# A change to a kernel

A Trainium2 kernel in raw Bass. Each change is traced through the code before it is run; then its result is given, and at the end why.

## The inputs

From the reference program:

~~~python
D_MODEL = 1024
BATCH = 1
SEQ = 1024
DEPTH = 2
N_MEM = 256
HEAD_DIM = 64
N_DIL_HEADS = 12
DIL_WIDTH = N_DIL_HEADS * HEAD_DIM
DIL_PATTERNS = ((128, 1), (512, 4), (2048, 16))
BLOCK = 128
N_SGU_GROUPS = 12
SGU_GROUP_DIM = 64
SGU_WIDTH = N_SGU_GROUPS * SGU_GROUP_DIM
CHUNK = 128
N_MEM_HEADS = 4
MEM_WIDTH = N_MEM_HEADS * HEAD_DIM
MIX_WIDTH = DIL_WIDTH + MEM_WIDTH
D_FF = ((-(-8 * D_MODEL // 3) + 255) // 256) * 256
DN_ALPHA = (2 * DEPTH) ** 0.25
DN_BETA = (8 * DEPTH) ** -0.25
N_A = (DEPTH + 1) // 2
N_B = DEPTH // 2
IN_A = 3 * DIL_WIDTH + MEM_WIDTH
IN_B = 2 * SGU_WIDTH + MEM_WIDTH
LN_EPS = 1e-5
kernel_name = "hybrid_dilated_gmlp_memory_deepnorm"
_drawn_inputs = setup_inputs
def setup_inputs(seed: int = 0) -> dict:
    key = jax.random.key(seed)
    ks = jax.random.split(key, 18)
    f32 = jnp.float32
    D = D_MODEL
    def nrm(k, shape, scale):
        return jax.random.normal(k, shape, f32) * scale
    return {
        "x": nrm(ks[0], (BATCH, SEQ, D), 1.0),
        "mem": nrm(ks[1], (BATCH, N_MEM, D), 1.0),
        "a_w_in": nrm(ks[2], (N_A, D, IN_A), D ** -0.5),
        "b_w_in": nrm(ks[3], (N_B, D, IN_B), D ** -0.5),
        "sgu_ln_g": 1.0 + nrm(ks[4], (N_B, SGU_WIDTH), 0.02),
        "sgu_ln_b": nrm(ks[5], (N_B, SGU_WIDTH), 0.02),
        "sgu_w_s": nrm(ks[6], (N_B, N_SGU_GROUPS, CHUNK, CHUNK), CHUNK ** -0.5),
        "sgu_b_s": 1.0 + nrm(ks[7], (N_B, N_SGU_GROUPS, CHUNK), 0.02),
        "w_mem_kv": nrm(ks[8], (DEPTH, D, 2 * MEM_WIDTH), D ** -0.5),
        "w_out": nrm(ks[9], (DEPTH, MIX_WIDTH, D), DN_BETA * MIX_WIDTH ** -0.5),
        "ln_mix_g": 1.0 + nrm(ks[10], (DEPTH, D), 0.02),
        "ln_mix_b": nrm(ks[11], (DEPTH, D), 0.02),
        "w_gate": nrm(ks[12], (DEPTH, D, D_FF), D ** -0.5),
        "w_up": nrm(ks[13], (DEPTH, D, D_FF), D ** -0.5),
        "w_down": nrm(ks[14], (DEPTH, D_FF, D), DN_BETA * D_FF ** -0.5),
        "ln_ffn_g": 1.0 + nrm(ks[15], (DEPTH, D), 0.02),
        "ln_ffn_b": nrm(ks[16], (DEPTH, D), 0.02),
    }
def setup_inputs(seed=0):
    import zlib
    import numpy as np
    out = dict(_drawn_inputs(seed))
    spreads = {}
    factors = {}
    for name, (base, spread) in spreads.items():
        noise = np.random.default_rng([zlib.crc32(name.encode()), seed]).standard_normal(out[name].shape)
        drawn = base * np.exp(spread * noise) if base else spread * noise
        out[name] = __import__('jax').numpy.asarray(drawn.astype(out[name].dtype))
    for name, factor in factors.items():
        out[name] = (out[name] * factor).astype(out[name].dtype)
    return out
~~~

## The kernel

This version passes the check below. Parts that the changes do not touch are left out, as marked.

~~~python
import numpy as np
import concourse.bass as bass
import concourse.mybir as mybir
F32 = mybir.dt.float32
F32R = mybir.dt.float32r
ALU = mybir.AluOpType
ACT = mybir.ActivationFunctionType
P = 128
S = 1024
D = 1024
M = 256
HD = 64
NT = S // P
# ... lines 14 to 43 left out
A_XTH, A_XTL, A_XR = 0, 32 * KB, 64 * KB
A_WH, A_WL, A_RAW = 96 * KB, 120 * KB, 144 * KB
A_MV, A_MO, A_X = 152 * KB, 176 * KB, 184 * KB
# ... lines 47 to 57 left out
def build(nc, a, out):
# ... lines 59 to 62 left out
    def sem(name):
        if name not in sems:
            sems[name] = nc.alloc_semaphore(name)
        return sems[name]
    XTh = at("XTh", [P, KT, S], F32R, A_XTH)
    XTl = at("XTl", [P, KT, S], F32R, A_XTL)
    XR = at("XR", [P, NT, D], F32, A_XR)
# ... lines 70 to 108 left out
    gb = at("gb", [P, 2, D], F32, A_X)
# ... lines 110 to 167 left out
    mv = small("mv", [P, NT, 2])
    rstd = small("rstd", [P, NT])
# ... lines 170 to 240 left out
    def split(pool, u, before=None, dst=None):
        slot, turn = slot_of(u), u % RS
        high, low = (Wh[:, slot, :], Wl[:, slot, :]) if dst is None else dst
        before = user_before(u) if before is None else before
        pool.wait_ge(raw_landed[turn], 16 * (u // RS + 1))
        if before is not None:
            pool.wait_ge(*(before if isinstance(before, tuple) else used(before)))
        nc.gpsimd.tensor_tensor(high, raw[:, turn, :], zcol[:, 0:1].to_broadcast([P, UNIT]),
                                ALU.add).then_inc(high_done, 1)
        pool.wait_ge(high_done, u + 1)
        nc.gpsimd.tensor_tensor(low, raw[:, turn, :], high.bitcast(F32), ALU.subtract).then_inc(split_done, 1)
# ... lines 252 to 259 left out
    def down_low_pool(pool, L, j):
        u = U_FFN[L] + 4 + j
        pool.wait_ge(high_done, u + 1)
        nc.gpsimd.tensor_tensor(Wdl[j][:, :], raw[:, u % RS, :], Wdh[j][:, :].bitcast(F32),
                                ALU.subtract).then_inc(split_done, 1)
    def split_values(pool, j):
# ... lines 266 to 268 left out
        nc.gpsimd.tensor_tensor(VEh[:, j, :], x, zcol[:, 0:1].to_broadcast([P, UNIT]), ALU.add).then_inc(high_done, 1)
        pool.wait_ge(high_done, u + 1)
        for part, (lo, hi) in zip(VEl, ((0, 512), (512, 768), (768, UNIT))):
            ins = nc.gpsimd.tensor_tensor(part[:, j, :], x[:, lo:hi], VEh[:, j, lo:hi].bitcast(F32), ALU.subtract)
# ... lines 273 to 337 left out
    def probs_free(g, n):
# ... lines 339 to 342 left out
        elif g == NMP and n < 4:
# ... lines 344 to 348 left out
    def at_(name, value=None):
        s = sem(f"att_{name}")
        return s if value is None else (s, value)
# ... lines 352 to 412 left out
    def plan(g, i):
# ... lines 414 to 417 left out
        elif g == 1:
            fills = [spread("q", 2, 0, 1, (4, 4)), spread("k", 2, 0, 3, (4, 4)), spread("v", 2, 0, 5, (4, 4)),
                     spread("turn", 2, 0, 7, (8,)), spread("q", 2, 1, 7, (8,))]
        elif g >= 8:
# ... lines 422 to 446 left out
    def leads(L):
# ... lines 448 to 451 left out
        for q, (g, x) in enumerate(steps):
            its = [j for j, (g2, i) in enumerate(seq) if g2 == g and items(kind_of(g))[i][0] == x]
            while done < len(steps) and done - q <= (1 if steps[done] == (8, 4) else LEAD[kind_of(steps[done][0])]):
# ... lines 455 to 458 left out
                elif not soon[its[0]]:
# ... lines 460 to 491 left out
    def fill_pe(pe, steps):
        for what, g, h, k0, k1 in steps:
            if what == "turn":
                v_turn_pe(pe, g, h)
            elif what == "vp":
                if k1 > k0:
                    vfill_pe(pe, g, k0, k1)
            elif k1 > k0:
# ... lines 500 to 667 left out
    def evacuate_act(act, steps):
        for what, g, h, k0, k1 in steps:
            if what == "turn":
                v_high_act(act, g, h)
            elif what == "vp":
                if k1 == KT:
                    vfill_act(act, g)
            elif what == "take":
                q_act(act, g, h)
            elif (what, g) != ("q", 9) and k1 == KT:
# ... lines 678 to 692 left out
    def rden_act(act, g, c):
        C = 4 * g + c
        act.wait_ge(*at_("inverse", C + 1))
# ... lines 696 to 731 left out
    def q_dve(dve, g, h):
        bf = buf(g)
        cs = slice(h * 512, h * 512 + 512)
        for hd in range(2):
            dve.wait_ge(*at_("q_high", 2 * rank(g, "q", h) + hd + 1))
            nc.vector.scalar_tensor_tensor(bf.Ql[hd][own(hd), cs], bank(proj_bank(g, "q", h))[own(hd), :], QSCALE,
                                           bf.Qh[own(hd), hd, cs].bitcast(F32), ALU.mult,
                                           ALU.subtract).then_inc(at_("q_low"), 1)
    def k_dve(dve, g, h):
        n = proj_cols(g, "k")
        for hd in range(2):
            K = buf(g).K(g, hd, h)
            dve.wait_ge(*at_("k_high", 2 * rank(g, "k", h) + hd + 1))
            nc.vector.tensor_tensor(K[other(hd), 0:n], bank(proj_bank(g, "k", h), n)[own(hd), :],
                                    K[own(hd), 0:n].bitcast(F32), ALU.subtract).then_inc(at_("k_low"), 1)
    def v_dve(dve, g, h):
# ... lines 748 to 752 left out
        for hd in range(2):
            ins = nc.vector.tensor_tensor(Vs[:, t:t + m, hd, other(hd)], src[:, :, hd, :],
                                          Vs[:, t:t + m, hd, own(hd)].bitcast(F32), ALU.subtract)
        ins.then_inc(at_("v_low"), 1)
    BEHIND = [("q", 1, 0), ("q", 1, 1), ("k", 1, 0), ("k", 9, 0)]
    def evacuate_dve(dve, steps, behind=False):
        for what, g, h, k0, k1 in steps:
# ... lines 760 to 763 left out
            elif what == "take":
                q_dve(dve, g, h)
            elif k1 == KT and what not in ("v", "vp") and (what, g) != ("q", 9):
                {"q": q_dve, "k": k_dve}[what](dve, g, h)
    def logits_dve(dve, g, n):
# ... lines 769 to 780 left out
        nc.vector.tensor_tensor_reduce(probs_of(g, n, 0, w), bank(u % SU, w), bias, -1.0, 3e38, ALU.add, ALU.min,
                                       mneg[:, n:n + 1]).then_inc(at_("logits"), 1)
    def pt_low_dve(dve, g, i):
# ... lines 784 to 787 left out
        nc.vector.tensor_tensor(PTl[:, b:b + n, :], bank(4 + gi % 2, n * P).rearrange("p (k q) -> p k q", q=P),
                                PTh[:, b:b + n, :].bitcast(F32), ALU.subtract).then_inc(at_("pt_low"), 1)
    def rden_dve(dve, g, c):
# ... lines 791 to 794 left out
        nc.vector.reciprocal(rden[:, 0:4], den[:, 4 * c:4 * c + 4]).then_inc(at_("inverse"), 1)
    def halves_dve(dve, g, c):
# ... lines 797 to 800 left out
        for hd in range(2):
            ins = nc.vector.tensor_tensor(Os[own(hd), :], bank(6 + C % 2, 256, 256 * hd)[own(hd), :], Ob[own(hd), :],
                                          ALU.add)
        ins.then_inc(at_("summed"), 1)
    def mix_dve(dve, g, c):
# ... lines 806 to 811 left out
        nc.vector.tensor_tensor(dst, bank(6 + C % 2, 256), Os[:, :], ALU.mult).then_inc(at_("mixed"), 1)
# ... lines 813 to 856 left out
    def turn_pe(pe, g, t, src, nk=KT, bb=0, after=None):
        if t >= 2:
            pe.wait_ge(*g("xt_low", t - 1 if after is None else after))
# ... lines 860 to 871 left out
    def turn_dve(dve, g, t, nk=KT, bb=0, high=XTh, low=XTl):
        dve.wait_ge(*g("xt_high", t + 1))
        nc.vector.tensor_tensor(low[:, 0:nk, t * P:(t + 1) * P], turned(t, nk, bb),
                                high[:, 0:nk, t * P:(t + 1) * P].bitcast(F32), ALU.subtract).then_inc(g("xt_low"), 1)
    def first_unit(g, c):
        return UNITS_BEFORE_LAST if g in gf and isinstance(c, int) and c == LAST else 16 * c
    def acc_bank(g, c, n):
        if isinstance(c, int) and c == 0 and n < 4 and g in go:
            return n if g is go[1] else (2, 3, 0, 1)[n]
        return 4 + n % 4
    def acc_pe(pe, g, c, u, lhs, rhs, ready, after=None, tiles=range(NT), halves=range(2)):
        pe.wait_ge(split_done, u + len(rhs))
        for t in tiles:
            ready(t)
            for h in halves:
                n = 2 * t + h
                if not (isinstance(c, int) and c * 16 + n < (8 if g in go else 4)):
                    pe.wait_ge(*g("added", first_unit(g, c) + n - 3 + g.credit))
                for k, (rh, rl) in enumerate(rhs):
                    lh, ll = lhs(k, t)
                    mm = three(bank(acc_bank(g, c, n)), lh, ll, rh[:, h * 512:(h + 1) * 512],
                               rl[:, h * 512:(h + 1) * 512], k == 0, k == len(rhs) - 1)
                mm.then_inc(g("product"), 1)
            if after:
                after(t)
    def acc_dve(dve, g, c, t, scaled=None, halves=range(2)):
        for h in halves:
            n = 2 * t + h
            dve.wait_ge(*g("product", first_unit(g, c) + n + 1))
            x = XR[:, t, h * 512:(h + 1) * 512]
            if scaled:
                nc.vector.scalar_tensor_tensor(x, x, scaled, bank(acc_bank(g, c, n)), ALU.mult,
                                               ALU.add).then_inc(g("added"), 1)
            else:
                nc.vector.tensor_tensor(x, x, bank(4 + n % 4), ALU.add).then_inc(g("added"), 1)
    def row_bank(g, j):
        if j < KT and g is gf[0]:
            return 4 + j % 4, (j - 4 if j >= 4 else None)
        if j < KT:
            return (j, None) if j < 4 else (2 + j % 2, j - 2)
        return 4 + (j + 2) % 4, (j - 4 if j >= KT + 4 else None)
    def row_turn(pe, g, j, c):
        h, k = j // KT, j % KT
        if k == 0:
            pe.wait_ge(*g("normed", 4 * h + 4))
        if j == KT or (j == 0 and g is gf[0]):
            pe.wait_ge(*g("added", first_unit(g, c) + 8 * (h + 1 if g is gf[0] else 2) + g.credit))
        b, before = row_bank(g, j)
        if before is not None:
            pe.wait_ge(*row_read(g, before))
        for i in range(4):
            mm = nc.tensor.transpose(bank(b, P, i * P), XR[:, 4 * h + i, k * P:(k + 1) * P], ident[:, :])
        mm.then_inc(g("row_turned"), 1)
    def norm_pe_after(pe, g, c):
        def after(t):
            for j in {5: range(4), 7: (4, 5)}.get(t, ()):
                row_turn(pe, g, j, c)
        return after
    def xt_unit(x, j):
        return x[:, j % KT, 512 * (j // KT):512 * (j // KT) + 512]
    def row_read(g, j):
        return g("odd_high" if j % 2 else "even_high", j // 2 + 1)
    def row_f32(g, j):
        return XF[j][:, :] if g in go else fbuf[:, j % 3, :]
    def row_act(act, g, j):
        act.wait_ge(*g("row_turned", j + 1))
        if j == 0:
            act.wait_ge(*g("col_landed", 32))
        if j >= 3 and g not in go:
            act.wait_ge(*g("xt_low", j - 2))
        k = j % KT
        nc.scalar.activation(row_f32(g, j), bank(row_bank(g, j)[0]), ACT.Identity, bias=gcol[:, 1, k:k + 1],
                             scale=gcol[:, 0, k:k + 1]).then_inc(g("affine"), 1)
        if j % 2:
            nc.scalar.activation(xt_unit(XTh, j), bank(row_bank(g, j)[0]), ACT.Identity, bias=gcol[:, 1, k:k + 1],
                                 scale=gcol[:, 0, k:k + 1]).then_inc(g("odd_high"), 1)
    def row_dve(dve, g, j):
        k = j % KT
        if j % 2 == 0:
            dve.wait_ge(*g("affine", j + 1))
            nc.vector.tensor_scalar(xt_unit(XTh, j), bank(row_bank(g, j)[0]), gcol[:, 0, k:k + 1], gcol[:, 1, k:k + 1],
                                    ALU.mult, ALU.add).then_inc(g("even_high"), 1)
# ... lines 954 to 960 stand in the diff
            return sem("final_dve"), FINAL.index(("shift", t)) + 1
        n = t if g is not gf[1] else sum(q not in DVE_SHIFT for q in range(t))
        return g("shifted", n + 1)
    def stats_dve(dve, g, c, t, halves=range(2)):
        for h in halves:
            dve.wait_ge(*g("added", first_unit(g, c) + 2 * t + h + 1 + g.credit))
            nc.vector.bn_stats(st[:, t, h, :], XR[:, t, h * 512:(h + 1) * 512]).then_inc(g("partial"), 1)
        if 1 not in halves:
            return
        dve.wait_ge(*g("partial", 2 * t + 2))
        nc.vector.bn_aggr(mv[:, t, :], st[:, t, 0:2, :].rearrange("p a b -> p (a b)")).then_inc(g("stats"), 1)
# ... lines 972 to 977 stand in the diff
    def norm_dve(dve, g, c, tiles):
        for t in tiles:
            acc_dve(dve, g, c, t, halves=range(1))
            if t > tiles[0]:
                rstd_dve(dve, g, t - 1)
# ... lines 983 to 989 stand in the diff
        for j in range(2):
            row_dve(dve, g, j)
        acc_dve(dve, g, c, 6)
        for j in range(2, 4):
            row_dve(dve, g, j)
        stats_dve(dve, g, c, 5)
        acc_dve(dve, g, c, 7)
        rstd_dve(dve, g, 5)
        for j in range(4, KT):
            row_dve(dve, g, j)
        stats_dve(dve, g, c, 6)
        stats_dve(dve, g, c, 7)
        rstd_dve(dve, g, 6)
        rstd_dve(dve, g, 7)
# ... lines 1004 to 1013 stand in the diff
    def root_act(act, g, t):
        act.wait_ge(*g("stats", t + 1))
        nc.scalar.activation(rstd[:, t:t + 1], mv[:, t, 1:2], ACT.Sqrt, bias=eps[:, 0:1]).then_inc(g("root"), 1)
    def normalise_act(act, g, t):
        act.wait_ge(*g("rstd", t + 1))
        nc.scalar.activation(XR[:, t, :], XR[:, t, :], ACT.Identity, bias=nmr[:, t:t + 1],
                             scale=rstd[:, t:t + 1]).then_inc(g("normed"), 1)
    def norm_act(act, g, tiles):
        for t in tiles:
            if t > tiles[0]:
                normalise_act(act, g, t - 1)
            root_act(act, g, t)
        normalise_act(act, g, tiles[-1])
    def out_norm_act(act, g):
        norm_act(act, g, range(5))
        for j in range(4):
            row_act(act, g, j)
        root_act(act, g, 5)
        for j in range(4, 6):
            row_act(act, g, j)
        normalise_act(act, g, 5)
        for j in range(6, KT):
            row_act(act, g, j)
        root_act(act, g, 6)
        root_act(act, g, 7)
        normalise_act(act, g, 6)
        normalise_act(act, g, 7)
    def norm_pool(pool, g, tiles, done=0, last=False):
        pool.wait_ge(*g("gb_landed", 32))
        gain, shift = (g_mem[:, 0, :], b_mem[:, 0, :]) if g is gf[0] else (gb[:, 0, :], gb[:, 1, :])
        for n, t in enumerate(tiles, done):
            if last:
                pool.wait_ge(*g("normed", t + 1))
                if t in DVE_GAIN:
                    continue
            else:
                pool.wait_ge(*g("row_turned", KT * (t // 4 + 1)))
            nc.gpsimd.tensor_tensor(XR[:, t, :], XR[:, t, :], gain, ALU.mult).then_inc(g("gained"), 1)
            if last and t in DVE_SHIFT:
                continue
            pool.wait_ge(*g("gained", n + 1))
            nc.gpsimd.tensor_tensor(XR[:, t, :], XR[:, t, :], shift, ALU.add).then_inc(g("shifted"), 1)
    def gains_pool(pool, g, tiles):
        pool.wait_ge(*g("gb_landed", 32))
        for t in tiles:
            for h in range(2):
                x = XR[:, t, h * 512:h * 512 + 512]
                nc.gpsimd.tensor_tensor(x, x, gb[:, 0, h * 512:h * 512 + 512], ALU.mult).then_inc(g("gained"), 1)
    def shifts_pool(pool, L, halves):
        pool.wait_ge(*go[L]("gb_scaled", 1))
        for n in halves:
            t, h = n // 2, n % 2
            pool.wait_ge(*gf[L]("added", 2 * t + 2 + gf[L].credit))
            x = XR[:, t, h * 512:h * 512 + 512]
            nc.gpsimd.tensor_tensor(x, x, gb[:, 1, h * 512:h * 512 + 512], ALU.add).then_inc(go[L]("shifted"), 1)
    def shifts_dve(dve, L, halves):
        dve.wait_ge(*go[L]("gb_scaled", 1))
        for n in halves:
            t, h = n // 2, n % 2
            dve.wait_ge(*gf[L]("added", 2 * t + 2 + gf[L].credit))
            x = XR[:, t, h * 512:h * 512 + 512]
            nc.vector.tensor_tensor(x, x, gb[:, 1, h * 512:h * 512 + 512], ALU.add).then_inc(go[L]("shifted"), 1)
    def load_cols(eng, g, gain, shift):
        with nc.allow_non_contiguous_dma(reason="1024 gains and shifts, once"):
            for i, w in enumerate((gain, shift)):
                eng.dma_start(gcol[:, i, :], w.rearrange("(k p) -> p k", p=P)).then_inc(g("col_landed"), 16)
    def load_row(eng, g, w, dst):
        n = w.shape[0]
        eng.dma_start(dst, w.rearrange("(a n) -> a n", a=1).to_broadcast([P, n])).then_inc(g("gb_landed"), 16)
    def load_gb(eng, g, gain, shift, dst):
        load_row(eng, g, gain, dst[:, 0, :])
        load_row(eng, g, shift, dst[:, 1, :])
    class Names:
        def __init__(self, phase, rises=(), layer=0, credit=0):
            self.phase, self.rises, self.layer, self.credit = phase, dict(rises), layer, credit
        def __call__(self, name, value=None):
            s = sem(f"{self.phase}_{name}")
            return s if value is None else (s, value + self.layer * self.rises.get(name, 0))
    NORM = {"row_turned": 2 * KT, "affine": 2 * KT, "odd_high": KT, "even_high": KT, "xt_low": 2 * KT, "stats": NT, "root": NT, "partial": 2 * NT, "inverse": NT,
            "rstd": NT, "normed": NT, "gained": NT, "shifted": NT, "gb_landed": 32,
            "col_landed": 32, "gb_scaled": 1}
    OUT = {**NORM, "gained": 2 * NT, "shifted": 2 * NT, "product": 16 * len(OUT_PARTS[0]), "added": 16 * len(OUT_PARTS[0])}
    MUL = {"prod": 7 * NS, "low": 7 * NS, "high": 7 * NS, "sum": 4 * NS, "tmp": 3 * NS, "comb": 3 * NS,
           "silu": 2 * NS, "gated": 2 * NS, "left_high": 8 * NP, "left_made": 11 * NP,
           "right_high": 7 * NP, "right_made": 11 * NP, "row0_landed": 16 * NP, "row1_landed": 16 * NP,
           "gate0_landed": 16 * NS, "gate1_landed": 16 * NS, "up_landed": 16 * NS,
           "t_high": 16, "t_low": 16, "t_raw": 16, "half": 4, "kept": 4, "joined": 6}
    FFN = {**NORM, "product": UNITS_OF_FFN, "added": UNITS_OF_FFN,
           **{x: 4 * NCONV for x in ("gate", "up", "silu", "gated", "hid_high", "hid_low")}}
    gi = Names("in")
    gm = [Names("memory", {"xt_turned": 2, "xt_high": 2, "xt_low": 2}, L) for L in range(2)]
    go = [Names("out", OUT, L) for L in range(2)]
    gf = [Names("ffn", FFN, L, 4) for L in range(2)]
    gs = [Names("mul", MUL, L) for L in range(2)]
    def ffn_slots(L):
        return [slot_of(U_FFN[L] + j) for j in range(6)]
    def ffn_pe(pe, L, c, first, last):
        g = gf[L]
        sl = ffn_slots(L)
        u = U_FFN[L] + c * 6
        start = 0
        down = [(Wdh[k], Wdl[k]) for k in range(2)] if first else [(Wh[:, q, :], Wl[:, q, :]) for q in sl[4:6]]
        def ready(t):
            if t % 4 == 0:
                pe.wait_ge(*g("hid_low", c * 4 + 2 * (t // 4) + 2 + 2))
        def products(tiles, after=None):
            acc_pe(pe, g, LAST if last else 0, u + 4,
                   lambda k, t: (hidh[:, k, t * P:(t + 1) * P], hidl[:, k, t * P:(t + 1) * P]), down, ready, after, tiles)
        def halves(units):
            for k in range(2):
                pe.wait_ge(*g("hid_low", c * 4 + 3 + k + 2))
                for n in units:
                    t, h = n // 2, n % 2
                    if k == 0:
                        pe.wait_ge(*g("added", UNITS_BEFORE_LAST + n - 3 + g.credit))
                    mm = three(bank(4 + n % 4), hidh[:, k, t * P:(t + 1) * P], hidl[:, k, t * P:(t + 1) * P],
                               down[k][0][:, h * 512:(h + 1) * 512], down[k][1][:, h * 512:(h + 1) * 512],
                               k == 0, k == 1)
# ... lines 1132 to 1226 left out
    def ffn_gated(dve, L, c, i):
# ... lines 1228 to 1235 left out
        nc.vector.tensor_tensor(hid[:, i % 2, :], silu[:, i % 2, :], up, ALU.mult).then_inc(g("gated"), 1)
    def ffn_low(dve, L, c, i):
# ... lines 1238 to 1240 left out
        nc.vector.tensor_tensor(hidl[:, m, h * 512:(h + 1) * 512], hid[:, i % 2, :],
                                hidh[:, m, h * 512:(h + 1) * 512].bitcast(F32),
                                ALU.subtract).then_inc(g("hid_low"), 1)
# ... lines 1244 to 1259 left out
    def t_raw_dve(dve, L, n, k):
        g = gs[L]
        if n == 3:
            dve.wait_ge(*go[L]("affine", 2 * KT))
            dve.wait_ge(*go[L]("xt_low", 2 * KT))
            dst, x, y, op = XF[12 + k], XF[12 + k], XF[8 + k], ALU.subtract
        elif n == 1:
            dve.wait_ge(*g("t_raw", t_raw(3, k)))
            dst, x, y, op = XF[8 + k], XF[8 + k], XF[k], ALU.subtract
        elif n == 2:
            dve.wait_ge(*g("t_raw", t_raw(1, k)))
            dst, x, y, op = XF[k], XF[12 + k], XF[k], ALU.add
        else:
            dve.wait_ge(*g("t_raw", t_raw(2, k)))
            dst, x, y, op = XF[4 + k], XF[4 + k], XF[k], ALU.subtract
# ... lines 1275 to 1289 left out
    def t_dve(dve, L, n, k):
        high, low = right(n)(k)
        dve.wait_ge(*gs[L]("t_high", t_done(n, k)))
        nc.vector.tensor_tensor(low, t_source(n, k), high.bitcast(F32), ALU.subtract).then_inc(gs[L]("t_low"), 1)
# ... lines 1294 to 1296 left out
    def join_dve(dve, L, m, j):
# ... lines 1298 to 1300 left out
        nc.vector.tensor_tensor(x, x, bank(2 * m + j), ALU.add).then_inc(gs[L]("joined"), 1)
# ... lines 1302 to 1333 left out
    def tile_pe(pe, L, p, j, first=False, second=False):
# ... lines 1335 to 1343 left out
        elif j:
            pe.wait_ge(*g("gated", 2 * s - 1))
        elif second:
# ... lines 1347 to 1389 left out
    def high_act(act, L, s, w, first=False):
# ... lines 1391 to 1397 left out
        elif first and w < 5:
            act.wait_ge(*g("t_low", t_done(3, 3)))
        elif not (first and w < 5):
# ... lines 1401 to 1412 left out
    def apart_dve(dve, L, j):
# ... lines 1414 to 1416 left out
        nc.vector.tensor_tensor(bank(apart(j)), tmp[2][:, :], bank(apart(j)), ALU.add).then_inc(g("joined"), 1)
# ... lines 1418 to 1424 left out
    def left_act(act, L, p, n, first=False):
# ... lines 1426 to 1432 left out
        elif n != "S2" and first:
            if n == "A11":
                act.wait_ge(*gf[L]("product", EARLY))
        elif n != "S2":
# ... lines 1437 to 1445 left out
    def right_act(act, L, p, d, first=False):
# ... lines 1447 to 1449 left out
        elif d == 2:
# ... lines 1451 to 1533 left out
    def low_pool(pool, L, s, w):
        pool.wait_ge(*gs[L]("high", 7 * s + W_HIGH[w]))
        nc.gpsimd.tensor_tensor(Rl[(w - 1) % 4][:, :], source(w), Rh[(w - 1) % 4][:, :].bitcast(F32),
                                ALU.subtract).then_inc(gs[L]("low"), 1)
    def sum_pool(pool, L, s, n):
        g = gs[L]
        gate, up = raw[:, 0, :], raw[:, 1, :]
        if n == 1:
            pool.wait_ge(*g("up_landed", 16 * s + 16))
            dst, x, y, op = S1[:, :], up[:, 0:512], up[:, 512:1024], ALU.add
        elif n == 3:
            pool.wait_ge(*g("gate0_landed", 16 * s + 16))
            pool.wait_ge(*g("sum", 4 * s + 1))
            dst, x, y, op = up[:, 0:512], gate[:, 0:512], up[:, 0:512], ALU.subtract
        elif n == 2:
            pool.wait_ge(*g("low", 7 * s + W_LOW[1]))
            pool.wait_ge(*g("sum", 4 * s + 2))
            dst, x, y, op = gate[:, 0:512], S1[:, :], gate[:, 0:512], ALU.subtract
        else:
            pool.wait_ge(*g("low", 7 * s + W_LOW[2]))
            pool.wait_ge(*g("sum", 4 * s + 3))
            dst, x, y, op = gate[:, 512:1024], gate[:, 512:1024], gate[:, 0:512], ALU.subtract
        nc.gpsimd.tensor_tensor(dst, x, y, op).then_inc(g("sum"), 1)
    def right_sum_pool(pool, L, p, n):
# ... lines 1558 to 1561 left out
        elif n == 2:
# ... lines 1563 to 1565 left out
        elif n == 3:
# ... lines 1567 to 1571 left out
        nc.gpsimd.tensor_tensor(dst, x, y, ALU.subtract).then_inc(g("right_made"), 1)
    def right_low_pool(pool, L, p, d):
        pool.wait_ge(*gs[L]("right_high", right_high(p, d)))
        nc.gpsimd.tensor_tensor(DRl[:, (d - 1) % 2, :], right_source(d), DRh[:, (d - 1) % 2, :].bitcast(F32),
                                ALU.subtract).then_inc(gs[L]("right_made"), 1)
# ... lines 1577 to 1664 left out
    def comb_dve(dve, L, s, i):
# ... lines 1666 to 1670 left out
        nc.vector.tensor_tensor(dst, src, bank((1, 2, 2)[i]), ALU.add).then_inc(g("comb"), 1)
    def mul_gated(dve, L, p, j, i, first=False):
# ... lines 1673 to 1678 left out
        elif first:
# ... lines 1680 to 1685 left out
        elif (j, i) == (1, 0) and first:
# ... lines 1687 to 1690 left out
        nc.vector.tensor_tensor(dst, tmp[i][:, :], up, ALU.mult).then_inc(g("gated"), 1)
    def left_sum_dve(dve, L, p, n, first=False):
        g = gs[L]
        a22 = left_source("A22", first)
        if n == "S3":
            dve.wait_ge(*g("left_made", left_made(p, "A11")))
            dst, x, y, op = bank(3), bank(3), early[:, :], ALU.subtract
        elif n == "S1":
            dve.wait_ge(*g("left_high", left_high(p, "A22")))
            dst, x, y, op = early[:, :], early[:, :], a22, ALU.add
        elif n == "S2":
            dve.wait_ge(*g("left_high", left_high(p, "S3 kept")))
            dst, x, y, op = late[:, :], a22, late[:, :], ALU.subtract
        else:
            dve.wait_ge(*g("left_made", left_made(p, "A12")))
            dst, x, y, op = bank(3), bank(3), late[:, :], ALU.subtract
        nc.vector.tensor_tensor(dst, x, y, op).then_inc(g("left_made"), 1)
    def left_low_dve(dve, L, p, n, first=False):
        dve.wait_ge(*gs[L]("left_high", left_high(p, "S3 kept" if n == "S3" else n)))
        nc.vector.tensor_tensor(DLl[n][:, :], left_source(n, first), DLh[n][:, :].bitcast(F32),
                                ALU.subtract).then_inc(gs[L]("left_made"), 1)
    def down_dve(dve, L, p, d, units=range(4)):
        _, row, half = DOWN[d]
        for i in units:
            dve.wait_ge(*gf[L]("product", DOWNS * p + EARLY + 4 * (d - 1) + i + 1))
            x = XR[:, 4 * row + i, 512 * half:512 * half + 512]
            nc.vector.tensor_tensor(x, x, bank(4 + i), ALU.add).then_inc(gf[L]("added"), 1)
# ... lines 1718 to 1802 left out
    def out_pe(pe, L, c, tiles, halves=range(2)):
# ... lines 1804 to 1817 left out
        acc_pe(pe, go[L], c, U_OUT[L] + ks[0], lambda i, t: out_lhs(ks[i], t), [out_rhs(L, k) for k in ks], ready,
               after=norm_pe_after(pe, go[L], c) if c == CLOSE[L] else None, tiles=tiles, halves=halves)
# ... lines 1820 to 1831 left out
    def wide_pe(pe, g, n, k0=0, k1=KT):
        j, t = n // NT, n % NT
        units = VUNITS if g is gvp else range(U_U, U_U + 6)
        if t == 0:
            pe.wait_ge(split_done, units[2 * j + 1] + 1)
        if g is gvp and n < NV + 4:
# ... lines 1838 to 1841 left out
        elif g is gvp:
            pe.wait_ge(*value_gelu(n - 4))
        elif n >= 4:
# ... lines 1845 to 1871 left out
    def sgu_pe(pe):
# ... lines 1873 to 1884 left out
        for n in range(3 * NT):
# ... lines 1886 to 1894 left out
            elif n in MIX_AT:
# ... lines 1896 to 1905 left out
    def sgu_act(act):
# ... lines 1907 to 1909 left out
        for n in range(NV, 3 * NT):
# ... lines 1911 to 1923 left out
            if n >= 2 * NT and n % 4 == 3:
                t0 = n % NT - 3
                act.wait_ge(*gsg("stats", t0 + 4))
                nc.scalar.activation(rstd[:, t0:t0 + 4], mv[:, t0:t0 + 4, 1], ACT.Sqrt,
# ... lines 1928 to 1934 left out
        act.wait_ge(*gsg("normed", 4))
        for q in range(4, NT):
            nc.scalar.activation(value_rows(q), value_rows(q), ACT.Identity, bias=nmr[:, q:q + 1],
                                 scale=rstd[:, q:q + 1]).then_inc(gsg("normed"), 1)
# ... lines 1939 to 1954 left out
        load_gb(act, go[1], a["ln_mix_g"][1], a["ln_mix_b"][1], gb)
# ... lines 1956 to 1965 left out
    def sgu_dve(dve):
        for n in range(3 * NT):
# ... lines 1968 to 1970 left out
            if n == 16:
                dve.wait_ge(*gsg("ws_high", 1))
                nc.vector.tensor_tensor(WSl[:, :, :], ps[:, 2048:2048 + NG * P].rearrange("p (g t) -> p g t", t=P),
                                        WSh[:, :, :].bitcast(F32), ALU.subtract).then_inc(gsg("ws_low"), 1)
            if j == 2:
                dve.wait_ge(*gsg("partial", n + 1))
                nc.vector.bn_aggr(mv[:, t, :], st[:, t, :, :].rearrange("p a b -> p (a b)")).then_inc(gsg("stats"), 1)
                if t % 4 == 3:
                    t0 = t - 3
                    dve.wait_ge(*gsg("root", t // 4 + 1))
                    nc.vector.reciprocal(rstd[:, t0:t0 + 4], rstd[:, t0:t0 + 4]).then_inc(gsg("rstd"), 1)
                    dve.wait_ge(*gsg("rstd", t // 4 + 1))
                    dve.wait_ge(*gsg("gb_landed", 32))
                    if t0:
                        nc.vector.scalar_tensor_tensor(nmr[:, t0:t0 + 4], mv[:, t0:t0 + 4, 0], -1.0, rstd[:, t0:t0 + 4],
                                                       ALU.mult, ALU.mult).then_inc(gsg("nmr"), 1)
                    for q in range(t0, t0 + 4):
                        if t0 == 0:
                            nc.vector.tensor_scalar(value_rows(q), value_rows(q), mv[:, q, 0:1], rstd[:, q:q + 1],
                                                    ALU.subtract, ALU.mult).then_inc(gsg("normed"), 1)
                        dve.wait_ge(*gsg("normed", q + 1))
                        nc.vector.tensor_tensor(value_rows(q), value_rows(q), over(0), ALU.mult).then_inc(gsg("gained"), 1)
                        if t0:
                            dve.wait_ge(*gsg("gained", q + 1))
                            nc.vector.tensor_tensor(value_rows(q), value_rows(q), over(1),
                                                    ALU.add).then_inc(gsg("shifted_late"), 1)
        dve.wait_ge(*gsg("bs_landed", 16))
        def gate(i):
            dve.wait_ge(*gsg("spatial", i + 1))
            nc.vector.tensor_scalar(head(i), bank(4 + i % 4).rearrange("p (t c) -> p t c", c=HD),
                                    bst[:, i:i + 1], None, ALU.add).then_inc(gsg("gate"), 1)
        def gated(n):
            dve.wait_ge(*gup("gelu", n + 1))
            dve.wait_ge(*gsg("gate", 4 * (n // NT) + 4))
            nc.vector.tensor_tensor(channels(n), channels(n), ub[:, n % 2, :], ALU.mult).then_inc(gup("gated"), 1)
        for n in sorted(MIX_AT):
            for i in MIX_AT[n]:
                dve.wait_ge(*gsg("v_high", i + 1))
                nc.vector.tensor_tensor(VSl[:, i % 2, :, :], head(i),
                                        VSh[:, i % 2, :, :].bitcast(F32), ALU.subtract).then_inc(gsg("v_low"), 1)
# ... lines 2011 to 2020 left out
        def turn(t):
# ... lines 2022 to 2024 left out
            nc.vector.tensor_tensor(XTl[:, 6:8, ts], MO[:, :, ts], XTh[:, 6:8, ts].bitcast(F32),
                                    ALU.subtract).then_inc(gup("mo_low"), 1)
# ... lines 2027 to 2036 left out
    def sgu_pool(pool):
        for t in range(NT // 2):
            pool.wait_ge(*gsg("gained", t + 1))
            nc.gpsimd.tensor_tensor(value_rows(t), value_rows(t), over(1), ALU.add).then_inc(gsg("shifted"), 1)
# ... lines 2041 to 2050 left out
    def _(sp):
# ... lines 2052 to 2073 left out
        def out_units(L):
            for k in range(KT):
                if L == 0 and k == 5:
                    for i in range(4):
# ... lines 2078 to 2081 left out
                        sp.dma_start(XR[:, 2 * i:2 * i + 2, :],
# ... lines 2083 to 2157 left out
        for t in range(NT):
            sp.wait_ge(*shifted(gf[1], t))
            sp.dma_start(out[0, t * P:(t + 1) * P, :], XR[:, t, :]).then_inc(sem("stored"), 16)
        sp.wait_ge(sem("stored"), 16 * NT)
    @block.gpsimd
    def _(pool):
        nc.gpsimd.memset(zcol[:, :], 0.0).then_inc(sem("zcol_set"), 1)
        pool.wait_ge(sem("zcol_set"), 1)
        def mix_pool(pool, i):
# ... lines 2167 to 2175 left out
            nc.gpsimd.tensor_tensor(XTh[:, j, :], src, zcol[:, 0:1].to_broadcast([P, S]), ALU.add
                                    ).then_inc(sem("mix_high"), 1)
            pool.wait_ge(sem("mix_high"), i + 1)
            nc.gpsimd.tensor_tensor(XTl[:, j, :], src, XTh[:, j, :].bitcast(F32), ALU.subtract
# ... lines 2180 to 2234 left out
        norm_pool(pool, gf[1], range(NT), last=True)
    @block.tensor
    def _(pe):
        pe.wait_ge(sem("const_landed"), 16)
        def turn_x(t):
            if t in X_FROM:
                pe.wait_ge(sem(f"x_landed{X_FROM.index(t)}"), 16)
            turn_pe(pe, gi, t, columns(XR[:, t, :]), bb=x_banks(t), after=X_AFTER[t])
# ... lines 2243 to 2299 left out
    def _(act):
# ... lines 2301 to 2304 left out
        for i in range(X_PARTS):
            act.dma_start(XR[:, X_FROM[i]:X_FROM[i + 1], :],
                          a["x"][0, P * X_FROM[i]:P * X_FROM[i + 1], :].rearrange("(t p) d -> p t d", p=P)
                          ).then_inc(sem(f"x_landed{i}"), 16)
        for t in range(2):
            turn_act(act, gm[0], t, bb=4, high=memTh)
        for t in range(2):
            turn_act(act, gi, t, bb=x_banks(t))
        k_act(act, 0, 0)
        for t in range(2, 6):
            turn_act(act, gi, t, bb=x_banks(t))
        q_act(act, 0, 0)
        turn_act(act, gi, 6, bb=x_banks(6))
        for L in range(2):
            attention_act(act, L)
            if L == 0:
                act.wait_ge(*at_("mixed", 32))
                nc.scalar.activation(XTh[:, NDP - 1, :], mixL[:, :], ACT.Copy).then_inc(sem("last_high"), 1)
                load_gb(act, go[0], a["ln_mix_g"][0], a["ln_mix_b"][0], gb)
            else:
                sgu_act(act)
            load_cols(act, go[L], a["ln_mix_g"][L], a["ln_mix_b"][L])
            out_norm_act(act, go[L])
            act.wait_ge(*go[L]("gb_landed", 32))
            nc.scalar.activation(gb[:, 1, :], gb[:, 1, :], ACT.Copy, scale=ALPHA).then_inc(go[L]("gb_scaled"), 1)
            def sums_act(i):
                if i == 1:
                    for j in range(2):
                        down_high_act(act, L, j)
                if i != 2:
                    return
                for k in range(4):
                    t_act(act, L, 2, k)
            ffn_first(lambda j: row_act(act, go[L], j), lambda i: ffn_silu(act, L, 0, i), lambda i: ffn_high(act, L, 0, i),
                      sums_act)
            load_cols(act, gf[L], a["ln_ffn_g"][L], a["ln_ffn_b"][L]) if L == 0 else None
            high_act(act, L, 0, 1, first=True)
            for j in range(4, len(T_ORDER)):
                if j == 12:
                    high_act(act, L, 0, 4, first=True)
                    high_act(act, L, 0, 3, first=True)
                t_act(act, L, *T_ORDER[j])
                if j == 5:
                    high_act(act, L, 0, 2, first=True)
            pair_act(act, L, 0, first=True)
            with act.Fori(1, NP - 1) as p:
                pair_act(act, L, p)
            pair_act(act, L, NP - 1, last=True)
            pair_last_act(act, L)
            act.wait_ge(*gf[L]("product", UNITS_BEFORE_LAST))
            if L == 0:
                act.wait_ge(sem("mix_low"), KT - 1)
                act.wait_ge(sem("last_low"), 1)
                for t in range(2):
                    act.dma_start(memraw[:, 1 - t, :], mem[:, t, :]).then_inc(sem("mem_landed1"), 16)
            else:
                load_gb(act, gf[1], a["ln_ffn_g"][1], a["ln_ffn_b"][1], gb)
            ffn_silu(act, L, 1, 2)
            norm_act(act, gf[L], range(4))
            ffn_high(act, L, 1, 2)
            if L == 0:
                for j in range(KT):
                    row_act(act, gf[0], j)
                nc.scalar.activation(warm[:, :], zcol[:, :], ACT.Silu)
            ffn_silu(act, L, 1, 3)
            ffn_high(act, L, 1, 3)
            if L == 0:
                act.wait_ge(*gf[0]("hid_low", 4 * NCONV + 2))
                load_row(act, gf[0], a["ln_ffn_b"][0], b_mem[:, 0, :])
                q_act(act, 8, 0)
                norm_act(act, gf[0], range(4, NT - 1))
                act.wait_ge(*gf[0]("product", UNITS_OF_FFN))
                turn_act(act, gm[1], 0, bb=1, high=memTh)
                root_act(act, gf[0], NT - 1)
                normalise_act(act, gf[0], NT - 1)
                turn_act(act, gm[1], 1, bb=2, high=memTh)
                for j in range(KT, 2 * KT):
                    row_act(act, gf[0], j)
                    if j == KT + 3:
                        k_act(act, 8, 0)
                    if j == KT + 5:
# ... lines 2386 to 2392 stand in the diff
            nc.vector.memset(Buf0.Ql[0][HD:P, :].bitcast(F32), 0.0).then_inc(at_("cleared"), 1)
            nc.vector.memset(Buf0.Ql[1][0:HD, :].bitcast(F32), 0.0).then_inc(at_("cleared"), 1)
        nc.vector.memset(eps[:, :], EPS).then_inc(sem("eps_set"), 1)
        for pt in (PTh, PTl):
            nc.vector.memset(pt[:, 0, :].bitcast(F32), 0.0).then_inc(at_("cleared"), 1)
        for t in range(2):
            turn_dve(dve, gm[0], t, bb=4, high=memTh, low=memTl)
        for t in range(2):
            turn_dve(dve, gi, t, bb=x_banks(t))
        k_dve(dve, 0, 0)
        for t in range(2, 6):
            turn_dve(dve, gi, t, bb=x_banks(t))
            if t == 3:
                clear_queries()
        dve.wait_ge(*at_("cleared", 4))
        q_dve(dve, 0, 0)
        for L in range(2):
            attention_dve(dve, L)
            if L == 0:
                out_dve(dve, 1)
                dve.wait_ge(sem("last_high"), 1)
                nc.vector.tensor_tensor(XTl[:, NDP - 1, :], mixL[:, :], XTh[:, NDP - 1, :].bitcast(F32),
                                        ALU.subtract).then_inc(sem("last_low"), 1)
            else:
                sgu_dve(dve)
            for c in range(CLOSE[L]):
                for t in range(2 if (L, c) == (0, 0) else 0, NT):
                    if (L, c) == (0, 0):
                        out_dve(dve, t)
                    else:
                        acc_dve(dve, go[L], c, t, ALPHA if c == 0 else None)
            if L == 0:
                dve.sem_inc(gf[L]("gated"), 2)
                dve.sem_inc(gf[L]("hid_low"), 2)
                dve.sem_inc(gf[L]("added"), 4)
            out_norm_dve(dve, go[L], CLOSE[L])
            def sums_dve(i):
                if i == 1:
                    for n, k in T_RAW:
                        t_raw_dve(dve, L, n, k)
                if i == 2:
                    for k in range(3):
                        t_dve(dve, L, 2, k)
                if i == 3:
                    t_dve(dve, L, 2, 3)
            ffn_first(lambda j: row_dve(dve, go[L], j), lambda i: ffn_gated(dve, L, 0, i),
                      lambda i: ffn_low(dve, L, 0, i), sums_dve)
            for t in range(NT):
                dve.wait_ge(*go[L]("gained", 2 * t + 2))
                acc_dve(dve, gf[L], 0, t, ALPHA)
                t_dve(dve, L, *T_ORDER[4 + t])
            for n, k in T_ORDER[12:14]:
                t_dve(dve, L, n, k)
            pair_dve(dve, L, 0, first=True)
            with dve.Fori(1, NP - 1) as p:
                pair_dve(dve, L, p)
            pair_dve(dve, L, NP - 1)
            pair_last_dve(dve, L)
            norm_dve(dve, gf[L], LAST, range(4))
            join_dve(dve, L, 0, 1)
            ffn_gated(dve, L, 1, 2)
            if L == 0:
                for j in range(4):
                    row_dve(dve, gf[0], j)
                ffn_low(dve, 0, 1, 2)
                for j in range(4, KT):
                    row_dve(dve, gf[0], j)
            else:
                ffn_low(dve, 1, 1, 2)
                for q in range(3):
                    final_dve(dve, q)
            join_dve(dve, L, 1, 0)
            join_dve(dve, L, 1, 1)
            ffn_gated(dve, L, 1, 3)
            ffn_low(dve, L, 1, 3)
# ... lines 2468 to 2475 stand in the diff
                    turn_dve(dve, gm[1], t, bb=1 + t, high=memTh, low=memTl)
                for j in range(KT, 2 * KT):
                    row_dve(dve, gf[0], j)
                    if j == KT + 5:
                        dve.wait_ge(*at_("cleared_again", 2))
                        q_dve(dve, 8, 0)
                    if j == KT + 3:
                        k_dve(dve, 8, 0)
                v_dve(dve, 8, 0)
    block.__exit__(None, None, None)
_INS = ["x", "mem", "a_w_in", "b_w_in", "sgu_ln_g", "sgu_ln_b", "sgu_w_s", "sgu_b_s", "w_mem_kv", "w_out",
        "ln_mix_g", "ln_mix_b", "w_gate", "w_up", "w_down", "ln_ffn_g", "ln_ffn_b"]
def kernel(**inputs):
    import concourse.bacc as bacc
    from concourse.bass_utils import run_bass_kernel_spmd
    nc = bacc.Bacc("TRN2", target_bir_lowering=False, num_devices=1, dynamic_dma_scratch_size=SCRATCH)
    arrays = {n: np.ascontiguousarray(inputs[n]) for n in _INS}
    arrays.update(zip(("c_bias", "c_ident"), tables()))
    a = {n: nc.dram_tensor(f"in_{n}", v.shape, mybir.dt.from_np(v.dtype), kind="ExternalInput").ap()
         for n, v in arrays.items()}
    out = nc.dram_tensor("out_0", (1, S, D), F32, kind="ExternalOutput").ap()
    build(nc, a, out)
    r = run_bass_kernel_spmd(nc, [{f"in_{n}": v for n, v in arrays.items()}], core_ids=[0])
    return r.results[0]["out_0"]
~~~

## The check

Each version is built for the chip and then run in the instruction-level simulator with its race detector on. The run must end, and the outputs must be finite and agree with the reference within bounds. A version can fail by a data race, a semaphore race, a deadlock, NaN or inf, wrong values, a read of memory that it has not written, or a refusal by the build. The simulator fills memory that was never written with NaN and refuses most reads of bytes that still belong to an earlier tile.

## Change 1, to the kernel above

~~~diff
--- before.py
+++ after.py
@@ -954,7 +954,7 @@
         dve.wait_ge(*row_read(g, j))
         nc.vector.tensor_tensor(xt_unit(XTl, j), row_f32(g, j), xt_unit(XTh, j).bitcast(F32),
                                 ALU.subtract).then_inc(g("xt_low"), 1)
-    DVE_GAIN, DVE_SHIFT = (6, 7), (1, 3, 5, 6, 7)
+    DVE_GAIN, DVE_SHIFT = (6, 7), (1, 3, 6, 7)
     FINAL = [(what, t) for t in DVE_SHIFT for what in ("gain", "shift") if what == "shift" or t in DVE_GAIN]
     def shifted(g, t):
         if g is gf[1] and t in DVE_SHIFT:
@@ -972,6 +972,8 @@
     def rstd_dve(dve, g, t):
         dve.wait_ge(*g("root", t + 1))
         nc.vector.reciprocal(rstd[:, t:t + 1], rstd[:, t:t + 1]).then_inc(g("inverse"), 1)
+        if g is gf[1] and t in DVE_GAIN:
+            return
         dve.wait_ge(*g("inverse", t + 1))
         nc.vector.tensor_scalar(nmr[:, t:t + 1], mv[:, t, 0:1], rstd[:, t:t + 1], -1.0, ALU.mult,
                                 ALU.mult).then_inc(g("rstd"), 1)
@@ -983,7 +985,8 @@
             stats_dve(dve, g, c, t, halves=range(1))
             acc_dve(dve, g, c, t, halves=range(1, 2))
             stats_dve(dve, g, c, t, halves=range(1, 2))
-        rstd_dve(dve, g, tiles[-1])
+        if not (g is gf[1] and tiles[-1] in DVE_GAIN):
+            rstd_dve(dve, g, tiles[-1])
     def out_norm_dve(dve, g, c):
         norm_dve(dve, g, c, range(5))
         acc_dve(dve, g, c, 5)
@@ -1004,10 +1007,15 @@
     def final_dve(dve, q):
         g = gf[1]
         if q in DVE_GAIN:
-            dve.wait_ge(*g("normed", q + 1))
-            nc.vector.tensor_tensor(XR[:, q, :], XR[:, q, :], gb[:, 0, :], ALU.mult).then_inc(sem("final_dve"), 1)
+            dve.wait_ge(*g("stats", q + 1))
+            nc.vector.scalar_tensor_tensor(XR[:, q, :], XR[:, q, :], mv[:, q, 0:1], gb[:, 0, :], ALU.subtract,
+                                           ALU.mult).then_inc(sem("final_dve"), 1)
             dve.wait_ge(sem("final_dve"), FINAL.index(("gain", q)) + 1)
-        elif q in DVE_SHIFT:
+            dve.wait_ge(*g("inverse", q + 1))
+            nc.vector.scalar_tensor_tensor(XR[:, q, :], XR[:, q, :], rstd[:, q:q + 1], gb[:, 1, :], ALU.mult,
+                                           ALU.add).then_inc(sem("final_dve"), 1)
+            return
+        if q in DVE_SHIFT:
             dve.wait_ge(*g("gained", q + 1))
         if q in DVE_SHIFT:
             nc.vector.tensor_tensor(XR[:, q, :], XR[:, q, :], gb[:, 1, :], ALU.add).then_inc(sem("final_dve"), 1)
@@ -2386,7 +2394,9 @@
                         v_act(act, 8, 0)
                 v_high_act(act, 8, 0)
             else:
-                norm_act(act, gf[1], range(4, NT))
+                norm_act(act, gf[1], range(4, 6))
+                for t in DVE_GAIN:
+                    root_act(act, gf[1], t)
     @block.vector
     def _(dve):
         def clear_queries():
@@ -2468,8 +2478,9 @@
             if L == 1:
                 final_dve(dve, 3)
                 norm_dve(dve, gf[1], LAST, range(4, NT))
-                for q in range(4, NT):
-                    final_dve(dve, q)
+                final_dve(dve, 6)
+                rstd_dve(dve, gf[1], NT - 1)
+                final_dve(dve, 7)
             else:
                 norm_dve(dve, gf[0], LAST, range(4, NT))
                 for t in range(2):
~~~

### Trace

1. The diff, hunk by hunk.
- Hunk 1: `DVE_SHIFT` loses tile 5. This touches `FINAL`, `shifted`, `norm_pool`, and the counts of `final_dve` and `ffn_shifted`.
- Hunk 2: `rstd_dve` returns after the reciprocal for `gf[1]`, tiles 6 and 7. No `nmr` write and no `ffn_rstd` increment for them.
- Hunk 3: `norm_dve` skips its closing `rstd_dve` when the group is `gf[1]` and the last tile is 6 or 7.
- Hunk 4: `final_dve` for tiles 6 and 7 becomes two `scalar_tensor_tensor` on `XR[:, q, :]`, reading `mv`, `rstd`, `gb`. They wait on `stats`, `final_dve`, `inverse`. The wait on `normed` goes.
- Hunk 5: ACT normalises tiles 4 and 5 only, then runs `root_act` for 6 and 7. This touches the total of `ffn_normed`.
- Hunk 6: the DVE tail is `final_dve(6)`, `rstd_dve(7)`, `final_dve(7)`; the calls for 4 and 5 go.

2. Semaphore base. `Names` adds `layer * rises`, so for `gf[1]` the waits on `stats`, `root`, `inverse`, `rstd`, `normed`, `gained`, `shifted` carry +8 (NT = 8). Layer 0 is unchanged: every new condition tests `g is gf[1]`, and hunk 5 lies in the `else` of `L == 0`. Each of those semaphores enters layer 1 as in the passing version.

3. `FINAL` and the stores. The new list is shift1, shift3, gain6, shift6, gain7, shift7, giving values 1 to 6. The DVE increments `final_dve` in this order: `final_dve(1)` gives 1, `final_dve(3)` gives 2, tile 6 gives 3 and 4, tile 7 gives 5 and 6. Calls 0 and 2 emit nothing. The in-function waits are `FINAL.index(("gain", 6)) + 1` = 3 and 5 for tile 7. The stores wait for 1, 2, 4, 6. List and increments agree.

4. `shifted` for pool tiles. `sum(q not in DVE_SHIFT for q in range(t))` gives 0 for t=0, 1 for t=2, 2 for t=4, 3 for t=5. The waits are 9, 10, 11, 12. Does the pool shift tile 5 now? `if last and t in DVE_SHIFT: continue` no longer fires for 5, so the pool waits `g("gained", n + 1)` = 14, which its own sixth gain gives, then shifts. Pool shifts run for 0, 2, 4, 5 and reach 12. The store of tile 5 is covered, provided the pool gets that far.

5. ACT and DVE handshake for tiles 4 to 7.
- ACT order: root4 (needs `stats` 13), normalise4 (`rstd` 13), root5 (`stats` 14), normalise5 (`rstd` 14), root6 (`stats` 15), root7 (`stats` 16).
- DVE order in `norm_dve(range(4, 8))`: tile 4 adds and stats (13); t=5: add half 0, `rstd_dve(4)` needs `root` 13 and gives `inverse` 13, `rstd` 13, then stats 14; t=6: `rstd_dve(5)` needs `root` 14, gives `rstd` 14, stats 15; t=7: `rstd_dve(6)` needs `root` 15, gives `inverse` 15 and returns, stats 16.
- Root 15 needs normalise5 passed (`rstd` 14, given at t=6) and `stats` 15 (given at t=6). Both precede the DVE wait at t=7. No cycle.
- The closing call is skipped since `tiles[-1]` = 7. For `range(4)` the last tile is 3, so that call stays.
- `rstd_dve(7)` needs `root` 16, which needs `stats` 16, already given. `inverse` reaches 16.
This chain ends on both engines.

6. The new DVE instructions.
- Tile 6, first: waits `stats` 15, raised by `bn_aggr` into `mv[:, 6, :]`. That `bn_aggr` waited `partial` 14+16, the `bn_stats` that read `XR[:, 6, :]` after the `added` waits. So the read of `mv[:, 6, 0:1]`, the earlier adds and the earlier `bn_stats` reads are all ordered before the write.
- Tile 6, second: waits `final_dve` 3 for `XR` and `inverse` 15 for `rstd[:, 6:7]`.
- Tile 7: `stats` 16, `final_dve` 5, `inverse` 16, the last raised by the `rstd_dve` just before. The Trainium skill, "VectorE: DVE Perf Modes", warns that a per-partition scalar written by the preceding DVE op is read stale without a semaphore; `dve.wait_ge(*g("inverse", q + 1))` supplies it.
- Operands: two SBUF tensors and one SBUF pointer scalar, all fp32, all from partition 0, shapes [128, 1024] and [128, 1]. Same quadrant, legal.
- Value: ((x − mean)·gain)·rstd + shift equals (x − mean)·rstd·gain + shift.

7. Is the read of `gb` ordered after `load_gb(act, gf[1], ...)`? No new wait on `gb_landed` is in `final_dve`. The pool waits `gb_landed` first, then raises `gained`; `final_dve(1)` waits `g("gained", 2)` = 10 on the DVE queue before any tile 6 or 7 instruction. The wait for both rows reaches the DVE through that chain.

8. The total of `ffn_normed`. Its only printed increment is in `normalise_act`. In layer 1 ACT runs it for tiles 0 to 3 (`norm_act(act, gf[L], range(4))`: 9 to 12) and now only for 4 and 5 (13, 14). The old `norm_act(range(4, NT))` gave 13 to 16. The new `final_dve` instructions increment `final_dve`, not `normed`. The semaphore stops at 14.

9. Who still waits above 14? `row_turn` waits `normed`, but is used for `gf[0]` and `go` in the printed lines. The DVE wait was removed. The pool remains: `norm_pool(pool, gf[1], range(NT), last=True)` runs
`pool.wait_ge(*g("normed", t + 1))` and only then `if t in DVE_GAIN: continue`.
- t=0: waits 9, gain, shift. t=4: waits 13. t=5: waits 14, gain, shift; `shifted` reaches 12.
- t=6: waits 7 + 8 = 15, emitted before the `continue`.
- t=7: waits 16.
Is 15 ever reached? By step 8 the count ends at 14, and no hunk alters `norm_pool`. In the passing version these two waits were met by normalise6 and normalise7, which hunk 5 removes. The pool stands on `ffn_normed >= 15` for ever.

10. What completes regardless. The stores need `shifted` 9 to 12 and `final_dve` 1, 2, 4, 6, none of which lies behind the pool's t=6 wait. SP reaches `stored` 128. PE, ACT and DVE finish their queues. Only the pool's stream does not end; the two waits are its last instructions. The waits on `ffn_rstd` top out at 14 (normalise5), equal to its new total, so no second stall arises there.

11. Weighing. The new accesses to `XR`, `mv`, `rstd` and `gb` are ordered (steps 6 and 7), the counts of `final_dve` and `shifted` agree (steps 3 and 4), and the arithmetic is right. The one fault is the pool's wait for `normed` 15 against a total of 14, certain on every schedule. The run should not end: the forecast is a hang on the GpSimd queue, reported as a deadlock.

Verdict before the run: it deadlocks (chance of passing: 6 in 100).

### Result

The version deadlocked.

~~~text
DeadlockException: Deadlock detected!
simulate(): machine quiescent with 5 timeline(s) still parked — deadlock:
  The program has branches, so an instruction said to be still to come may never run.
  Core 0: PL is stuck at I-1899 (EventSemaphore, just after kernel.py:1063): ffn_normed (Sem161) is 14 and must be >= 15. Everything found on this core that adds to it has run; ACT I-15579 (Activation, kernel.py:1027) is the last in program order.
  Core 0: ACT is stuck at I-19531 (EventSemaphore, just after kernel.py:1024): barrier_Pool_Activation_PE_DVE_SP_release (Sem97) is 0 and must be >= 1. PL I-19540 (EventSemaphore) would add 4, but comes 4 instructions after I-1899, where PL is stuck.
  Core 0: SP is stuck at I-19537 (EventSemaphore, just after kernel.py:2168): barrier_Pool_Activation_PE_DVE_SP_release (Sem97) is 0 and must be >= 1. PL I-19540 (EventSemaphore) would add 4, but comes 4 instructions after I-1899, where PL is stuck.
  Core 0: DVE is stuck at I-19535 (EventSemaphore, just after kernel.py:1015): barrier_Pool_Activation_PE_DVE_SP_release (Sem97) is 0 and must be >= 1. PL I-19540 (EventSemaphore) would add 4, but comes 4 instructions after I-1899, where PL is stuck.
  Core 0: PE is stuck at I-19533 (EventSemaphore, just after kernel.py:281): barrier_Pool_Activation_PE_DVE_SP_release (Sem97) is 0 and must be >= 1. PL I-19540 (EventSemaphore) would add 4, but comes 4 instructions after I-1899, where PL is stuck.
~~~

## Trying a fix

Steps 8 and 9 of the trace found this fault: the message has PL at I-1899 needing `ffn_normed` 15 while it holds 14, with ACT I-15579 its last increment. ACT, SP, DVE and PE wait only for the closing barrier. Skip tiles 6 and 7 before `norm_pool` waits.

~~~diff
--- before.py
+++ after.py
@@ -1052,7 +1052,7 @@
         for n, t in enumerate(tiles, done):
             if last:
-                pool.wait_ge(*g("normed", t + 1))
                 if t in DVE_GAIN:
                     continue
+                pool.wait_ge(*g("normed", t + 1))
             else:
                 pool.wait_ge(*g("row_turned", KT * (t // 4 + 1)))
~~~

The pool now waits for `ffn_normed` 9 to 14 only, all of which ACT supplies, and passes over tiles 6 and 7, for which it issues nothing. Gains still count 9 to 14, and shifts reach 12. The four other engines had already reached the closing barrier, so a further stall is unlikely. What remains is a value fault in the new DVE sequence that the deadlock report hid; its waits cover each operand, so that risk is small. Chance of passing: 94 in 100.

The patched version passed the check.

The run confirms that the pool's waits were the only fault that the check finds in this version; the patched version was not run on a chip. The patch cures the fault: the pool no longer waits, for tiles 6 and 7, for increments that the change removed, and no part of the change or overlap is given up. The call `norm_pool(pool, gf[1], range(NT), last=True)` could be mended instead, with `range(6)`.

## Why change 1 failed

A wait for at least a count is never met when the count lies above the total of all increments; the rule comes from the code's counts and the message. Before the change, `norm_act(act, gf[1], range(4, NT))` normalised tiles 6 and 7 as well and met both waits. In this call, its last, the pool touches neither tile, so the dropped waits guarded no access. A chip would hang as well (not run); the Trainium skill, "Debugging Trainium Hangs", lists unsatisfiable semaphore waits as a cause of hangs.

The trace in hindsight. The forecast was right. Steps 8 and 9 decided it. Step 10 is false in two points. The first: "PE, ACT and DVE finish their queues. Only the pool's stream does not end". Five timelines are parked: ACT, SP, DVE and PE stand at the closing barrier that PL releases. The second: the two waits are not the pool's last instructions, since the barrier release I-19540 comes 4 instructions after I-1899. Step 8 rested on printed increments, with lines left out; the message bears it out, as everything found on the core that adds to the semaphore had run. The pass of the patched version, with only the pool's wait moved, supports steps 3 to 7 in the simulator.

To carry over. When a change removes an instruction that increments a semaphore for some tiles, recount that semaphore's final total and compare it with every wait on every engine, including a wait emitted just before a `continue` that skips the tile's work.
